# A change to a kernel

A Trainium2 kernel in raw Bass. Each change is traced through the code before it is run; then its result is given, and at the end why.

## The inputs

From the reference program:

~~~python
D_MODEL = 1024
BATCH = 1
SEQ = 256
DEPTH = 1
N_HEADS_A = 8
HEAD_DIM = 64
WIDTH_A = N_HEADS_A * HEAD_DIM
IDX_HEADS = 8
IDX_DIM = 64
TOPK_MAX = 256
N_HEADS_B = 8
WIDTH_B = N_HEADS_B * HEAD_DIM
N_BUCKETS = 32
MAX_DISTANCE = 128
PEER_HEADS = 8
N_KEYS = 128
N_EXPERTS = N_KEYS * N_KEYS
PEER_QDIM = 256
PEER_HALF = PEER_QDIM // 2
PEER_TOPK = 16
Q_BLOCK = 128
TOK_CHUNK = 128
EPS = 1e-6
IN_SPLIT_SIZES = (WIDTH_A, WIDTH_A, WIDTH_A,
                  IDX_HEADS * IDX_DIM, IDX_DIM, IDX_HEADS,
                  WIDTH_B, WIDTH_B, WIDTH_B,
                  D_MODEL, D_MODEL)
IN_WIDTH = 3 * WIDTH_A + IDX_HEADS * IDX_DIM + IDX_DIM + IDX_HEADS + 3 * WIDTH_B + 2 * D_MODEL
N_META = 16
NORM_EPS = 1e-6
SSM_WIDTH = D_MODEL // 2
SSM_GROUP = 16
SSM_GROUPS = SSM_WIDTH // SSM_GROUP
SSM_STATE = 64
ML_WIDTH = D_MODEL
ML_HEADS = 4
ML_HEAD_DIM = ML_WIDTH // ML_HEADS
ML_CHUNK = 64
ML_CONV = 4
ML_QKV_BLOCK = 4
PEER_NKEYS = 128
PEER_HALF_2 = PEER_QDIM // 2
def setup_inputs(seed=0):
    out = dict(first_inputs(seed))
    for name, value in second_inputs(seed + 1).items():
        if name != "x":
            out[name + "_2"] = value
    return out
def setup_inputs(seed=0):
    import zlib
    import numpy as np
    out = dict(_drawn_inputs(seed))
    spreads = {}
    factors = {'b_ada': 3.443,
     'norm1_g': 2.896,
     'norm2_g': 2.737,
     'ssm_a_re_2': 64.0,
     'ssm_a_im_2': 39.536,
     'ssm_log_dt_2': 43.128,
     'ssm_b_re_2': 52.456,
     'ssm_b_im_2': 51.352,
     'ssm_c_re_2': 52.552,
     'ssm_c_im_2': 50.632,
     'ssm_w_glu_2': 11.217,
     'ssm_b_glu_2': 191.916,
     'ml_conv_b_2': 3.104,
     'ml_norm_g_2': 4.787,
     'norm2_g_2': 5.036,
     'final_norm_g_2': 21.984,
     'ml_skip_2': 3.291}
    for name, (base, spread) in spreads.items():
        noise = np.random.default_rng([zlib.crc32(name.encode()), seed]).standard_normal(out[name].shape)
        drawn = base * np.exp(spread * noise) if base else spread * noise
        out[name] = __import__('jax').numpy.asarray(drawn.astype(out[name].dtype))
    for name, factor in factors.items():
        out[name] = (out[name] * factor).astype(out[name].dtype)
    return out
~~~

## The kernel

This version passes the check below. Parts that the changes do not touch are left out, as marked.

~~~python
import math
from contextlib import ExitStack
import numpy as np
import concourse.bass as bass
from concourse import mybir
F32 = mybir.dt.float32
I32 = mybir.dt.int32
U32 = mybir.dt.uint32
ALU = mybir.AluOpType
ACT = mybir.ActivationFunctionType
AX = mybir.AxisListType
P = 128
D = 1024
KD = D // P
TOK = 256
# ... lines 16 to 18 left out
HEADS = 8
# ... lines 20 to 42 left out
ADA_TILES = 6 * KD
ADA_SLOTS = 8
ADA_FIRST = 2 * KD
# ... lines 46 to 101 left out
        self.sem, self.base = sem, CREDIT
    def at(self, n):
        return n + self.base
    def advance(self, n):
        self.base += n
class Chain:
    def __init__(self, eng, steps):
        self.eng, self.steps = eng, steps
# ... lines 110 to 112 left out
    def wait(self):
        self.eng.wait_ge(self.steps.sem, self.steps.base)
    def then(self, ins):
        self(ins)
        self.wait()
# ... lines 118 to 120 left out
    what, at, unit, size = LOADS[n]
# ... lines 122 to 139 left out
def arrived(k, eng, c):
    n = k.at + c
    slot = LOADS[n][2] % HALVES
    eng.wait_ge(k.w_loaded[slot], ARRIVED[n])
# ... lines 144 to 147 left out
def linear_t(k, ntiles, nk, rhs, cols, evac, who="alt", between=None, on_pool=None):
# ... lines 149 to 154 left out
    with nc.Block() as block:
# ... lines 156 to 172 left out
        def emptying(eng, name):
            for j in range(ntiles):
                if mine(j) == name:
                    eng.wait_ge(k.tile_ready.sem, k.tile_ready.at(j + 1))
                    evac(name, j, k.bank[j % BANKS][:, 0:cols]).then_inc(emptied[name].sem, 1)
                    if name == "dve" and between is not None:
                        between(eng, j)
# ... lines 180 to 184 left out
            @block.vector
            def _(dve):
                emptying(dve, "dve")
        if on_pool is not None:
            @block.gpsimd
            def _(pool):
                on_pool(pool)
    k.at += nchunks
    k.tile_ready.advance(ntiles)
    if who == "alt":
        k.act_emptied.advance(ntiles // 2)
        k.dve_emptied.advance(ntiles // 2)
    else:
        emptied[who].advance(ntiles)
def copy_to(k, dst):
    def evac(name, i, ps):
        out = dst[:, bass.ds(i, 1), :].rearrange("p a n -> p (a n)")
        if name == "act":
            return k.nc.scalar.activation(out, ps, ACT.Copy)
# ... lines 204 to 230 stand in the diff
                sp.dma_start(k.x[:, :, META:], args["x_t"]).then_inc(k.x_dma, 16)
                for c in range(ADA_SLOTS):
                    ada_load(k, sp, c)
                sp.wait_ge(k.const_dma, 48)
                while FREED_BY[k.loaded] < 0:
                    load(k, sp, k.loaded)
# ... lines 237 to 260 stand in the diff
            def _(pool):
                pool.memset(k.eps[:, 0:1], EPS)
                pool.memset(k.ones[:, :], 1.0).then_inc(k.probs_ready.sem, 1)
                for n in SIGNALS + PEER_SIGNALS:
                    pool.sem_inc(k.counters[n].sem, CREDIT)
# ... lines 266 to 304 stand in the diff
    nc = k.nc
    FIRST = ADA_FIRST + 20
    def between(dve, i):
        j = ADA_FIRST + 2 * (i // 2)
        ada_column(k, dve, j)
# ... lines 310 to 316 stand in the diff
        @block.sync
        def _(sp):
            refill(k, sp, 5, k.tile_ready, [2, 4, 6, 8, 10])
        @block.tensor
        def _(pe):
            for c in range(4):
                arrived(k, pe, c)
                w = chunk(k, c).rearrange("p (k n) -> p k n", k=KD)
                for tt in range(TT):
                    for kk in range(KD):
                        ins = nc.tensor.matmul(k.bank[2 * c + tt][:, 0:256], k.h[:, kk, tt * P:(tt + 1) * P], w[:, kk, :],
                                               start=kk == 0, stop=kk == KD - 1)
                    ins.then_inc(k.tile_ready.sem, 1)
            arrived(k, pe, 4)
            w = chunk(k, 4).rearrange("p (k n) -> p k n", k=KD)
            pe.wait_ge(k.act_emptied.sem, k.act_emptied.at(1))
            for kk in range(KD):
                ins = nc.tensor.matmul(k.bank[0][:, 0:TOK], w[:, kk, 0:P], k.h[:, kk, 0:TOK],
                                       start=kk == 0, stop=kk == KD - 1)
# ... lines 336 to 343 left out
        def _(act):
            for c in range(4):
                act.wait_ge(k.tile_ready.sem, k.tile_ready.at(2 * c + 1))
                nc.scalar.activation(v[:, 0, c * 256:(c + 1) * 256], k.bank[2 * c][:, 0:256], ACT.Copy)\
                    .then_inc(k.act_emptied.sem, 1)
            act.wait_ge(k.tile_ready.sem, k.tile_ready.at(9))
            nc.scalar.activation(kit[:, :], k.bank[0][:, 0:TOK], ACT.Copy)
# ... lines 351 to 365 left out
        def _(pool):
            pool.wait_ge(k.bias_rows.sem, k.bias_rows.at(HEADS))
            pool.dma_start(k.bias_dram, row).then_inc(k.bias_dma, 16)
            pool.wait_ge(k.bias_dma, 16)
            src = bass.AP(k.bias_dram.tensor, P - 1, [[HEADS * 3 * P - 1, P], [3 * P, HEADS], [1, 2 * P]])
            pool.dma_start(bias1[:, :, :], src).then_inc(k.bias_dma, 16)
# ... lines 372 to 375 left out
def block1_attention(k, pt, v, kit, wi, bias0, bias1, yt):
# ... lines 377 to 383 left out
    with ExitStack() as ctx:
# ... lines 385 to 403 left out
        with nc.Block() as block:
# ... lines 405 to 408 left out
            def _(pe):
# ... lines 410 to 426 left out
                def extra(n):
# ... lines 428 to 431 left out
                    if n % 2 == 0:
                        pe.wait_ge(k.extra_out.sem, k.extra_out.at(j - 1))
# ... lines 434 to 436 left out
                    if n % 2:
                        ins.then_inc(k.extra_tile.sem, 1)
# ... lines 439 to 470 left out
            def _(act):
                def copy(n):
                    act.wait_ge(flipped.sem, flipped.at(n + 1))
                    act.wait_ge(valued.sem, valued.at(n - 1))
                    nc.scalar.activation(prt[:, n % 2, 0:items[n][1] + 1, :].rearrange("p a b -> p (a b)"),
                                         k.bank[2 + n % 2][:, 0:width(n)], ACT.Copy).then_inc(copied.sem, 1)
# ... lines 477 to 494 left out
                for n in range(n_items + 2):
# ... lines 496 to 499 left out
                    if n % 2 == 0 and 2 <= n and n // 2 - 1 < EXTRA:
                        j = n // 2 - 1
                        if j == 0:
                            act.wait_ge(k.bias_dma, 16)
                        act.wait_ge(k.extra_tile.sem, k.extra_tile.at(j + 1))
                        nc.scalar.activation(pt[:, 20 + j, :], k.bank[6 + j % 2][:, 0:TOK], ACT.Copy).then_inc(k.extra_out.sem, 1)
            @block.vector
            def _(dve):
# ... lines 508 to 524 left out
                def top_eight():
                    for tt in range(TT):
                        ch(nc.vector.max(best[:, tt, :], score[:, tt, 0:P * (tt + 1)]))
                    ch.wait()
# ... lines 529 to 531 left out
                    ch.wait()
                def apply_choice():
# ... lines 534 to 539 left out
                    dve.wait_ge(k.bias_dma, 32)
# ... lines 541 to 596 left out
    for sig in (qk, mid, prob, flipped, copied, valued, done):
        sig.advance(n_items)
    for sig in (logit, idx, idx_relu, idx_used):
        sig.advance(n_idx)
    for sig in (k.extra_tile, k.extra_out):
        sig.advance(EXTRA)
    k.at += EXTRA // 2
def merge1(k, pt, yt, merged):
    nc = k.nc
    with ExitStack() as ctx:
        part = ctx.enter_context(nc.sbuf_tensor("part", [P, 4, TOK], F32))
        with nc.Block() as block:
# ... lines 609 to 626 left out
            def _(act):
                for side in range(2):
                    g = pt[:, 20 + 8 * side:28 + 8 * side, :]
                    nc.scalar.activation(g, g, ACT.Sigmoid).then_inc(k.recip_ready.sem, 1)
            @block.vector
            def _(dve):
                ch = Chain(dve, k.dve_step)
                dve.wait_ge(k.recip_ready.sem, k.recip_ready.at(2))
# ... lines 635 to 652 left out
def project_and_square(k, src, gate, sq, root, held=None):
    nc = k.nc
    added, squared, made = k.dve_emptied, k.sq_ready, k.tile_ready
    with nc.Block() as block:
# ... lines 657 to 660 left out
        def _(pe):
            def total(i):
                pe.wait_ge(squared.sem, squared.at(i + 1))
# ... lines 664 to 676 left out
            total(KD - 1).then_inc(k.probs_ready.sem, 1)
        @block.vector
        def _(dve):
            if held is not None:
                gain, inverse = held
# ... lines 682 to 685 left out
                ch.wait()
# ... lines 687 to 694 left out
        def _(act):
            nc.scalar.activation(k.eps[:, 1:2], k.eps[:, 0:1], ACT.Sqrt)
            for i in range(KD):
                act.wait_ge(added.sem, added.at(i + 1))
                nc.scalar.activation(sq[:, i, :], k.x[:, i, META:], ACT.Square).then_inc(squared.sem, 1)
            act.wait_ge(k.probs_ready.sem, k.probs_ready.at(1))
# ... lines 701 to 703 left out
    for sig in (added, squared, made):
        sig.advance(KD)
def peer_layer(k, layer, gelu, gate, gain, shift, out=None):
    nc = k.nc
    T, X = slice(0, GATHERED), slice(GATHERED, P)
# ... lines 709 to 715 left out
    after = [GATES_FROM + g * (NB - GATES_FROM) // NGROUPS for g in range(NGROUPS)]
# ... lines 717 to 722 left out
    with ExitStack() as ctx:
# ... lines 724 to 765 left out
        scaled = k.dve_emptied
# ... lines 767 to 771 left out
        sq = work[:, 0:KD * TOK].rearrange("p (k t) -> p k t", t=TOK)
# ... lines 773 to 777 left out
        both = htok[:, TALL + TOK:TALL + TOK + KD]
# ... lines 779 to 782 left out
        with nc.Block() as block:
            @block.sync
            def _(sp):
# ... lines 786 to 790 left out
                if last:
                    for c in range(0, KD, 2):
                        sp.wait_ge(k.recip_ready.sem, k.recip_ready.at(c + 2))
                        sp.dma_start(out[:, c:c + 2, :], k.h[:, c:c + 2, 0:TOK]).then_inc(k.out_dma, 16)
                    sp.wait_ge(k.out_dma, 16 * KD // 2)
# ... lines 796 to 807 left out
            def _(pe):
                def query(tt, c):
# ... lines 810 to 812 left out
                    pe.wait_ge(k.act_emptied.sem, k.act_emptied.at(NC2 * tt + c - 3))
# ... lines 814 to 819 left out
                def score(tt):
                    arrived(k, pe, PASS * tt + PH)
                    keys = chunk(k, PASS * tt + PH).rearrange("p (c n) -> p c n", n=NKEYS)
                    for q in range(4):
                        pe.wait_ge(k.act_emptied.sem, k.act_emptied.at(NC2 * tt + 4 * q + 4))
# ... lines 825 to 875 left out
                def total_early():
                    if not last:
                        pe.wait_ge(k.squared.sem, k.squared.at(1))
                        for kk in range(KD):
                            total(4, msq, kk, slice(0, META))
                    for kk in range(KD):
                        if kk % 4 == 0:
                            pe.wait_ge(k.squared.sem, k.squared.at(kk // 4 + (1 if last else 2)))
                        ins = total(2, sq, kk, front)
                    ins.then_inc(k.totalled.sem, 1)
                    if not last:
                        for kk in range(KD):
                            pe.wait_ge(k.squared.sem, k.squared.at(kk + 4))
                            ins = total(3, wsq, kk, front)
                        ins.then_inc(k.totalled.sem, 1)
                def total_late():
                    for kk in range(KD):
                        if last:
                            pe.wait_ge(k.squared.sem, k.squared.at(early_squares + kk + 1))
# ... lines 895 to 898 left out
                        pe.wait_ge(k.squared.sem, k.squared.at(early_squares + kk + 1))
# ... lines 900 to 920 left out
                for q in range(3):
                    nc.tensor.matmul(k.bank[5 + q][:, 0:3 * DENSE], zeros[:, 0:P], zeros, start=True, stop=False,
                                     skip_group_check=True)
# ... lines 924 to 931 left out
            def _(act):
                def scores(n):
                    act.wait_ge(k.scored.sem, k.scored.at(n + 1))
                    nc.scalar.activation(s[:, n // 4, 4 * (n % 4):4 * (n % 4) + 4, :].rearrange("p a n -> p (a n)"),
                                         k.bank[4 + n % 4][:, :], ACT.Copy).then_inc(k.keyed.sem, 1)
# ... lines 937 to 945 left out
                def one_hots(g):
# ... lines 947 to 951 left out
                    ch.wait()
# ... lines 953 to 968 left out
                for tt in range(TT):
                    for kk in range(KD if shift is not None else 0):
                        h = k.h[:, kk, tt * P:(tt + 1) * P]
                        act.wait_ge(scaled.sem, scaled.at(KD * tt + kk + 1))
                        nc.scalar.activation(h, h, ACT.Identity, bias=shift[:, kk:kk + 1]).then_inc(normed.sem, 1)
                    for c in range(NC2):
                        act.wait_ge(k.tile_ready.sem, k.tile_ready.at(NC2 * tt + c + 1))
                        nc.scalar.activation(qt[:, c, tt * P:(tt + 1) * P], k.bank[c % 4][:, 0:P], ACT.Copy)\
                            .then_inc(k.act_emptied.sem, 1)
# ... lines 978 to 1010 left out
                def rooted(dst, src):
                    return nc.scalar.activation(dst, src, ACT.Sqrt, bias=k.eps[:, 0:1], scale=1.0 / D)
                nc.scalar.activation(k.eps[:, 1:2], k.eps[:, 0:1], ACT.Sqrt)
                if not last:
                    nc.scalar.activation(msq, meta, ACT.Square).then_inc(k.squared.sem, 1)
                for n in range(2):
                    act.wait_ge(k.joined.sem, k.joined.at(4 * n + 4))
                    nc.scalar.activation(sq[:, 4 * n:4 * n + 4, front], k.x[:, 4 * n:4 * n + 4, META:META + GATHERED], ACT.Square)\
                        .then_inc(k.squared.sem, 1)
                if not last:
                    for i in range(KD):
                        square(wsq, k.x, i, front, g1).then_inc(k.squared.sem, 1)
# ... lines 1023 to 1025 left out
                rooted(root1[:, front], k.bank[2][:, 0:GATHERED]).then_inc(k.rooted.sem, 1)
                if not last:
                    act.wait_ge(k.inverted.sem, k.inverted.at(1))
                    rooted(root2[:, META:META + GATHERED], inv12[:, front]).then_inc(k.rooted.sem, 1)
                for i in range(KD):
# ... lines 1031 to 1035 left out
                    ins.then_inc(k.squared.sem, 1)
                act.wait_ge(k.totalled.sem, k.totalled.at(2 if last else 3))
                rooted(root1[:, back], k.bank[0][:, 0:DENSE]).then_inc(k.rooted.sem, 1)
                if not last:
                    act.wait_ge(k.inverted.sem, k.inverted.at(2))
                    rooted(root2[:, META + GATHERED:], inv12[:, back]).then_inc(k.rooted.sem, 1)
            @block.vector
            def _(dve):
                ch = Chain(dve, k.dve_step)
                def turn(n):
                    if n:
                        ch(nc.vector.tensor_copy(extra[(n - 1) * Q:n * Q, :], acc[X, :]))
                    ch.wait()
# ... lines 1049 to 1220 left out
                def scale_out(cols, n, lead):
# ... lines 1222 to 1234 left out
                    dve.wait_ge(k.rooted.sem, k.rooted.at(2 * n))
# ... lines 1236 to 1271 left out
    for sig in {scaled, normed}:
# ... lines 1273 to 1277 left out
    for sig in (k.shifted, k.exped, k.chosen):
        sig.advance(TT)
    for sig in (k.hots, k.spread, k.gated, k.evicted, k.multiplied):
        sig.advance(NGROUPS)
    for sig in (k.pre, k.geld, k.w_used):
        sig.advance(NB)
    k.weighed.advance(len(mixed))
    for sig in (k.dotted, k.carried, k.paired, k.added):
        sig.advance(NP)
    for sig in (k.listed, k.summed, k.zeroed):
# ... lines 1288 to 1300 left out
def block2_inputs(k, ux, zg, mixed, s5):
# ... lines 1302 to 1307 left out
    with ExitStack() as ctx:
        pw = ctx.enter_context(nc.sbuf_tensor(k.name("s5_pw"), [P, 4, S5G], F32))
        t2 = mixed[:, :, :].rearrange("p a n -> p (a n)").rearrange("p (g m) -> p g m", g=HG)
        with nc.Block() as block:
# ... lines 1312 to 1315 left out
            def _(pe):
                for j in range(NTILES):
# ... lines 1318 to 1320 left out
                    pe.wait_ge(k.act_emptied.sem, k.act_emptied.at(j - BANKS + 1))
# ... lines 1322 to 1331 left out
            def _(act):
                act.wait_ge(k.s5_dma, 48)
                nc.scalar.activation(tmp[:, 0, :], par[:, 2, :], ACT.Exp).then_inc(k.recip_ready.sem, 1)
                for j in range(NTILES):
                    act.wait_ge(k.tile_ready.sem, k.tile_ready.at(j + 1))
                    if j < NUX:
                        nc.scalar.activation(ux[:, j, :], k.bank[j % BANKS][:, 0:TALL], ACT.Copy).then_inc(k.act_emptied.sem, 1)
                    else:
                        nc.scalar.activation(zg[:, j - NUX, :], k.bank[j % BANKS][:, 0:TOK], ACT.Sigmoid)\
                            .then_inc(k.act_emptied.sem, 1)
                    if j == 20:
                        act.wait_ge(k.qk_ready.sem, k.qk_ready.at(1))
                        s5_group_inputs(k, act, s5, mixed, 0)
                    if j == 1:
                        act.wait_ge(k.sq_ready.sem, k.sq_ready.at(1))
                        nc.scalar.activation(phs[:, 1, :], tmp[:, 2, :], ACT.Sin).then_inc(k.recip_ready.sem, 1)
                        nc.scalar.activation(tmp[:, 3, :], tmp[:, 2, :], ACT.Sin, scale=0.5).then_inc(k.recip_ready.sem, 1)
                        nc.scalar.activation(tmp[:, 1, :], tmp[:, 1, :], ACT.Tanh).then_inc(k.recip_ready.sem, 1)
            @block.gpsimd
            def _(pool):
                pool.dma_start(par[:, :, :], k.args["s5_par"]).then_inc(k.s5_dma, 16)
                pool.dma_start(cmat[:, :, :, :], k.args["s5_c"]).then_inc(k.s5_dma, 16)
                pool.dma_start(bm[:, :, :], k.args["s5_b"]).then_inc(k.s5_dma, 16)
                pool.memset(cgrp[:, :, :], 0.0)
            @block.vector
            def _(dve):
# ... lines 1358 to 1361 left out
                dve.wait_ge(k.s5_dma, 48)
                dve.wait_ge(k.recip_ready.sem, k.recip_ready.at(1))
# ... lines 1364 to 1378 left out
                nc.vector.tensor_scalar(T(1), T(1), 0.5, None, ALU.mult).then_inc(k.sq_ready.sem, 1)
                masks()
                dve.wait_ge(k.recip_ready.sem, k.recip_ready.at(4))
# ... lines 1382 to 1415 left out
                ch.wait()
                dve.nop().then_inc(k.qk_ready.sem, 1)
# ... lines 1418 to 1448 left out
def s5_group_inputs(k, act, s5, mixed, ct):
# ... lines 1450 to 1455 left out
        ins = nc.scalar.activation(dst[:, 1, j, S5N:], s5.bm[:, ct, 0:S5N], ACT.Copy, scale=opposite)
    ins.then_inc(k.act_step.sem, 1)
# ... lines 1458 to 1461 left out
def s5_branch(k, ux, mixed, zg, s5):
# ... lines 1463 to 1470 left out
    with nc.Block() as block:
# ... lines 1472 to 1509 left out
        def _(dve):
# ... lines 1511 to 1515 left out
            def scan(g):
                ch.wait()
# ... lines 1518 to 1520 left out
            for g in range(S5G):
# ... lines 1522 to 1530 left out
                ch.wait()
# ... lines 1532 to 1552 left out
    for sig in (bu, bused, scanned, k.tile_ready):
# ... lines 1554 to 1558 left out
def mlstm_buffers(k, ux, s5):
    ml = K()
    wide = s5.rot[:, :, :, :].rearrange("p a g t -> p (a g t)")
    at = [0]
# ... lines 1563 to 1582 left out
    after = ml.bd.rearrange("p m n -> p (m n)")
# ... lines 1584 to 1595 left out
    for kk in range(KD):
        ins = k.nc.tensor.matmul(bank, w[:, kk, (j % 2) * P:(j % 2 + 1) * P], k.h[:, kk, META:], start=kk == 0, stop=kk == KD - 1)
    return ins
def glu_conv(k, mixed, zg, ml):
# ... lines 1600 to 1604 left out
    bank = lambda n: k.bank[n % BANKS][:, 0:TOK]
    with nc.Block() as block:
# ... lines 1607 to 1610 left out
        def _(pool):
            for dst, name in ((ml.wbd, "ml_bd"), (ml.wif, "ml_wif"), (ml.bif, "ml_bif"), (ml.sel, "sel")):
                pool.dma_start(dst, k.args[name]).then_inc(k.ml_dma, 16)
# ... lines 1614 to 1650 left out
        def _(dve):
# ... lines 1652 to 1654 left out
            ch.wait()
            for j in range(3):
# ... lines 1657 to 1660 left out
                ch.wait()
            dve.nop().then_inc(convolved.sem, 1)
# ... lines 1663 to 1669 left out
            dve.wait_ge(k.ml_dma, 64)
# ... lines 1671 to 1683 left out
def mlstm_projections(k, zg, ml):
# ... lines 1685 to 1689 left out
    with nc.Block() as block:
# ... lines 1691 to 1694 left out
        def _(pe):
# ... lines 1696 to 1713 left out
            for j in range(2):
# ... lines 1715 to 1720 left out
                if j == 1:
                    pe.wait_ge(k.extra_out.sem, k.extra_out.at(1))
                gate_tile(k, pe, 0, j, k.bank[3][:, j * TOK:(j + 1) * TOK]).then_inc(k.extra_tile.sem, 1)
            pe.wait_ge(rowed.sem, rowed.at(2))
            pe.wait_ge(k.extra_out.sem, k.extra_out.at(2))
# ... lines 1726 to 1733 left out
        def values(eng, n, copy, sig):
            t0, t1, _ = KEY_TILES[n // 2]
            side = n % 2
            eng.wait_ge(valued.sem, valued.at(n + 1))
            copy(vn[0:t1 - t0, n // 2, side * 512:(side + 1) * 512], k.bank[(5, 6, 7, 0, 1, 2)[n]][0:t1 - t0, :]).then_inc(sig.sem, 1)
        @block.scalar
        def _(act):
            for m in range(0, 3 * KD, 2):
                act.wait_ge(made.sem, made.at(m + 1))
                nc.scalar.activation(qkv[:, m, :], k.bank[m % 4][:, 0:TALL], ACT.Copy).then_inc(by_act.sem, 1)
            act.wait_ge(k.sq_ready.sem, k.sq_ready.at(1))
            nc.scalar.activation(R(3), R(2), ACT.Exp, scale=-1.0).then_inc(k.act_step.sem, 1)
            act.wait_ge(k.act_step.sem, k.act_step.at(1))
            nc.scalar.activation(R(3), R(3), ACT.Ln, bias=1.0).then_inc(k.recip_ready.sem, 1)
            for n in range(0, 6, 2):
                values(act, n, lambda o, i: nc.scalar.activation(o, i, ACT.Copy), by_act)
            for j in range(2):
                act.wait_ge(k.extra_tile.sem, k.extra_tile.at(j + 1))
                nc.scalar.activation(zg[:, 18 + j, :], k.bank[3][:, j * TOK:(j + 1) * TOK], ACT.Copy).then_inc(k.extra_out.sem, 1)
# ... lines 1753 to 1755 left out
        def _(dve):
# ... lines 1757 to 1764 left out
            nc.vector.scalar_tensor_tensor(R(2), R(1), -1.0, R(1), ALU.mult, ALU.max).then_inc(k.sq_ready.sem, 1)
            ch.then(nc.vector.tensor_scalar(R(1), R(1), 0.0, None, ALU.min))
            dve.wait_ge(k.recip_ready.sem, k.recip_ready.at(1))
# ... lines 1768 to 1784 left out
    for sig in (k.extra_tile, k.extra_out, rowed, flipped):
        sig.advance(2)
    for sig in (k.sq_ready, k.recip_ready, k.act_step):
# ... lines 1788 to 1801 left out
def mlstm_heads(k, zg, ml):
# ... lines 1803 to 1806 left out
    raised, gated, squared, rooted, inverted, scaled, turned = (k.tile_ready, k.sq_ready, k.squared, k.rooted, k.inverted,
# ... lines 1808 to 1817 left out
    with nc.Block() as block:
# ... lines 1819 to 1826 left out
        def _(pe):
            def extra(j):
# ... lines 1829 to 1831 left out
                pe.wait_ge(k.extra_out.sem, k.extra_out.at(j - 1))
# ... lines 1833 to 1835 left out
                ins.then_inc(k.extra_tile.sem, 1)
# ... lines 1837 to 1859 left out
            def turn(h):
                pe.wait_ge(scaled.sem, scaled.at(2 * h + 2))
                if h >= 2:
                    pe.wait_ge(k.extra_out.sem, k.extra_out.at(h + 1))
# ... lines 1864 to 1867 left out
                ins.then_inc(turned.sem, 1)
# ... lines 1869 to 1888 left out
        def _(act):
            def gate(j):
                act.wait_ge(k.extra_tile.sem, k.extra_tile.at(j + 1))
                nc.scalar.activation(zg[:, 20 + j, :], k.bank[j % 2][:, 0:TOK], ACT.Copy).then_inc(k.extra_out.sem, 1)
# ... lines 1893 to 1898 left out
            for h in range(MH):
                for tt in range(TT):
                    act.wait_ge(gated.sem, gated.at(2 * h + tt + 1))
                    act.wait_ge(squared.sem, squared.at(2 * h + tt - 1))
                    nc.scalar.activation(square[:, tt, :], hz[:, h, tt, :], ACT.Square, accum_out=root[:, 0, h, tt:tt + 1])\
                        .then_inc(squared.sem, 1)
            act.wait_ge(squared.sem, squared.at(2 * MH))
            nc.scalar.activation(root[:, 1, :, :], root[:, 0, :, :], ACT.Sqrt, bias=k.eps[:, 0:1], scale=1.0 / MDH)\
                .then_inc(rooted.sem, 1)
            gate(1)
            act.wait_ge(inverted.sem, inverted.at(1))
            for h in range(MH):
                for tt in range(TT):
                    nc.scalar.activation(hz[:, h, tt, :], hz[:, h, tt, :], ACT.Copy, scale=root[:, 2, h, tt:tt + 1])\
                        .then_inc(scaled.sem, 1)
                if h >= 2:
                    gate(h)
            act.wait_ge(k.extra_out.sem, k.extra_out.at(EXTRA))
            nc.scalar.activation(zg[:, 18:24, :], zg[:, 18:24, :], ACT.Sigmoid)
        @block.vector
        def _(dve):
            ch = Chain(dve, k.dve_step)
            def mask(h):
                row = k.bank[h // 2][:, (h % 2) * TOK:(h % 2 + 1) * TOK]
# ... lines 1923 to 1951 left out
            dve.wait_ge(rooted.sem, rooted.at(1))
            nc.vector.reciprocal(root[:, 2, :, :], root[:, 1, :, :]).then_inc(inverted.sem, 1)
            for h in range(MH):
                dve.wait_ge(turned.sem, turned.at(h + 1))
                for o in range(2):
                    i = 2 * h + o
                    nc.vector.scalar_tensor_tensor(ht[:, i, :], k.bank[(2, 3, 0, 1)[h]][:, o * TOK:(o + 1) * TOK],
                                                   k.vec("ml_norm_g_2")[:, i:i + 1], skipped[:, i, :], ALU.mult, ALU.add)
    raised.advance(2)
    for sig in (scored, summed, used, valued, turned):
        sig.advance(MH)
    for sig in (masked, decayed, weighed):
        sig.advance(3 * MH)
    for sig in (gated, squared, scaled):
        sig.advance(2 * MH)
    for sig in (rooted, inverted, k.pool_step):
        sig.advance(1)
    for sig in (k.extra_tile, k.extra_out):
# ... lines 1970 to 1976 stand in the diff
def build(nc, args, out, stop=None):
    k = K()
    k.nc, k.args, k.at, k.loaded, k.rows_taken, k.names = nc, args, 0, 0, 0, {}
    def name(n):
        k.names[n] = k.names.get(n, -1) + 1
        return f"{n}_{k.names[n]}"
    k.name = name
    with ExitStack() as ctx:
        sb = lambda n, s, d=F32: ctx.enter_context(nc.sbuf_tensor(n, s, d))
# ... lines 1986 to 1992 stand in the diff
        k.w_loaded = [ctx.enter_context(nc.semaphore(f"w_loaded{i}")) for i in range(HALVES)]
# ... lines 1994 to 2001 stand in the diff
        k.x = sb("x", [P, KD, TALL])
        k.h = sb("h", [P, KD, TALL])
        k.const = sb("const", [P, NCONST])
        k.onehot = sb("onehot", [BUCKETS, 3 * P])
        k.rel = sb("rel", [BUCKETS, HEADS])
        k.ones = sb("ones", [P, P])
        k.eps = sb("eps", [P, 2])
        vecs = sb("vecs", [P, NVEC])
        k.vec = lambda n: vecs[:, VEC[n]]
        k.mod = sb("mod", [P, 6 * KD])
        k.gain = sb("gain", [P, 2, KD])
        k.choice = sb("choice", [P, 3, TOK])
        def done(what):
            return stop == what
        def finish(src):
            with nc.Block() as block:
                @block.sync
                def _(sp):
                    sp.dma_start(out, src).then_inc(k.out_dma, 16)
                    sp.wait_ge(k.out_dma, 16)
# ... lines 2022 to 2028 left out
        with ExitStack() as ctx1:
            sb1 = lambda n, s: ctx1.enter_context(nc.sbuf_tensor(n, s, F32))
            pt = sb1("proj_t", [P, 36, TOK])
            v = sb1("values", [P, TT, D])
            kit = sb1("ki_t", [P, TOK])
            wi = sb1("wi", [P, 16])
            bias0 = sb1("bias0", [P, HEADS, P])
            bias1 = sb1("bias1", [P, HEADS, 2 * P])
            with ExitStack() as ctx2:
                k.ada = ctx2.enter_context(nc.sbuf_tensor("ada", [P, ADA_SLOTS, 2, D], F32))
                k.cond = ctx2.enter_context(nc.sbuf_tensor("cond", [P, D], F32))
                row = pt[:, 20:32, :].rearrange("p a n -> p (a n)").rearrange("p (h n) -> p h n", h=HEADS)
# ... lines 2041 to 2107 left out
def layout(a):
# ... lines 2109 to 2120 left out
    put("in1", np.concatenate([part(0), part(1), part(3), part(6), part(7)], 1))
    put("in1g", np.concatenate([part(9), part(10)], 1))
    put("v1", np.concatenate([part(2), part(8)], 1))
    ki = dense[first("ki")].reshape(P, KD, 256)
    for at, i in ((0, 4), (64, 4), (128, 5)):
        ki[:, :, at:at + part(i).shape[1]] = part(i).reshape(KD, P, -1).transpose(1, 0, 2)
# ... lines 2127 to 2132 left out
    for s, wq, keys, u, v in (("1", "peer_wq", "peer_sub_keys", "peer_u", "peer_v"),
                              ("2", "peer_w_q_2", "peer_sub_keys_2", "peer_u_2", "peer_v_2")):
        put("wq" + s, a[wq][0])
        dense[first("keys" + s)] = a[keys][0].reshape(2 * PH, NKEYS, P).transpose(2, 0, 1).reshape(P, CHUNK)
        tables["ut" + s] = np.ascontiguousarray(a[u][0].reshape(NKEYS, P, KD, P).transpose(0, 3, 2, 1)).reshape(NKEYS, P, D)
        tables["uv" + s] = np.concatenate([a[u][0], a[v][0]], 1)
    w = a["w_in_2"][0]
    put("in2", np.concatenate([w[:, 0:1536], w[:, 2560:3584], w[:, 1536:2560]], 1))
    put("in2g", w[:, 3584:3840])
    put("in2h", w[:, 3840:])
    put("glu", a["ssm_w_glu_2"][0])
    put("ssmout", a["w_ssm_out_2"][0])
    put("mlout", a["w_ml_out_2"][0])
    put("out2", a["w_out_2"][0])
    vecs = np.empty((P, NVEC), np.float32)
    for n, s in VEC.items():
        vecs[:, s] = a[n].reshape(-1, P).T
    twice = lambda x: np.concatenate([x, x], 0)
    def apart(x):
        y = np.zeros(x.shape[:-1] + (SIDE + MH,), np.float32)
        y[..., 0:MH], y[..., SIDE:] = x[..., 0:MH], x[..., MH:]
        return y
# ... lines 2155 to 2161 stand in the diff
        "x_t": np.ascontiguousarray(a["x"][0].T.reshape(KD, P, TOK).transpose(1, 0, 2)),
        "meta_t": np.ascontiguousarray(a["meta_tokens_2"].T.reshape(KD, P, META).transpose(1, 0, 2)),
        "const": constants(),
        "onehot": buckets(),
        "rel_bias": a["rel_bias"],
        "s5_par": np.ascontiguousarray(twice(np.stack(
            [a["ssm_a_re_2"][0].T, a["ssm_a_im_2"][0].T, np.broadcast_to(a["ssm_log_dt_2"][0][None], (S5N, S5G))], 1))),
        "s5_c": np.ascontiguousarray(twice(np.stack(
            [a["ssm_c_re_2"][0].transpose(2, 0, 1), a["ssm_c_im_2"][0].transpose(2, 0, 1)], 1))),
        "s5_b": np.ascontiguousarray(b.reshape(4, P, 2 * S5N).transpose(1, 0, 2)),
        "ml_bd": np.ascontiguousarray(np.stack([a[n][0].reshape(KD, P, 4) for n in ("ml_wq_2", "ml_wk_2", "ml_wv_2")])
                                      .reshape(3 * KD, P, 4).transpose(1, 0, 2)),
        "ml_wif": apart(a["ml_w_if_2"][0].reshape(3 * KD, P, 2 * MH).transpose(1, 0, 2)),
        "ml_bif": apart(a["ml_b_if_2"][0].reshape(1, 2 * MH)).T.copy(),
        "sel": np.ascontiguousarray(np.broadcast_to(np.eye(MH, dtype=np.float32)[:, :, None], (MH, MH, P))),
    }
def kernel(**inputs):
    import concourse.bacc as bacc
    from concourse.bass_utils import run_bass_kernel_spmd
    nc = bacc.Bacc("TRN2", target_bir_lowering=False, num_devices=1)
    arrays = layout(inputs)
    args = {n: nc.dram_tensor(f"in_{n}", x.shape, F32, kind="ExternalInput").ap() for n, x in arrays.items()}
    out = nc.dram_tensor("out", (P, KD, TOK), F32, kind="ExternalOutput").ap()
    build(nc, args, out)
    r = run_bass_kernel_spmd(nc, [{f"in_{n}": x for n, x in arrays.items()}], core_ids=[0])
    return np.ascontiguousarray(r.results[0]["out"].transpose(1, 0, 2).reshape(D, TOK).T)[None]
~~~

## The check

Each version is built for the chip and then run in the instruction-level simulator with its race detector on. The run must end, and the outputs must be finite and agree with the reference within bounds. A version can fail by a data race, a semaphore race, a deadlock, NaN or inf, wrong values, a read of memory that it has not written, or a refusal by the build. The simulator fills memory that was never written with NaN and refuses most reads of bytes that still belong to an earlier tile.

## Change 1, to the kernel above

~~~diff
--- before.py
+++ after.py
@@ -204,27 +204,32 @@
         return k.nc.vector.tensor_copy(out, ps)
     return evac
 def ada_load(k, eng, c):
-    eng.dma_start(k.ada[:, c % ADA_SLOTS, :, :], k.args["ada"][:, 2 * c:2 * c + 2, :])\
-        .then_inc(k.ada_loaded[c] if c < ADA_SLOTS else k.ada_more[c % ADA_SLOTS], 16)
+    if c < ADA_SLOTS:
+        eng.dma_start(k.ada[:, c, :, :], k.args["ada_rows"][:, c, :, :]).then_inc(k.ada_loaded[c], 16)
+    else:
+        eng.dma_start(k.ada[:, c % ADA_SLOTS, :, :], k.args["ada"][:, 2 * (c - ADA_SLOTS):2 * (c - ADA_SLOTS) + 2, :])\
+            .then_inc(k.ada_more[c % ADA_SLOTS], 16)
 def ada_column(k, dve, j):
     c = j // 2
     if j % 2 == 0:
-        if c < ADA_SLOTS:
-            dve.wait_ge(k.ada_loaded[c], 16)
-        else:
-            dve.wait_ge(k.ada_more[c % ADA_SLOTS], 16 * (c // ADA_SLOTS))
+        dve.wait_ge(k.ada_more[c % ADA_SLOTS], 16 * (c // ADA_SLOTS))
     w = k.ada[:, c % ADA_SLOTS, j % 2, :]
     k.nc.vector.tensor_tensor_reduce(w, w, k.cond[:, :], 1.0, 0.0, ALU.mult, ALU.add, k.mod[:, j:j + 1])\
         .then_inc(k.ada_done.sem, 1)
 def ada_finish(k, dve, ch, j0, j1):
-    dve.wait_ge(k.ada_done.sem, k.ada_done.at(j1))
+    dve.wait_ge(k.ada_done.sem, k.ada_done.at(j1 - ADA_FIRST))
     ch.then(k.nc.vector.tensor_tensor(k.mod[:, j0:j1], k.mod[:, j0:j1], k.vec("b_ada")[:, j0:j1], ALU.add))
 def opening(k, vecs, row, rel):
     nc, args = k.nc, k.args
     with ExitStack() as ctx:
         sq = ctx.enter_context(nc.sbuf_tensor(k.name("sq"), [P, KD, TOK], F32))
         rs = ctx.enter_context(nc.sbuf_tensor(k.name("rs"), [P, 2, TOK], F32))
+        c_col = ctx.enter_context(nc.sbuf_tensor("cond_col", [P, KD], F32))
+        wide = ctx.enter_context(nc.sbuf_tensor("cond_wide", [P, KD, 32], F32))
+        modrow = ctx.enter_context(nc.sbuf_tensor("mod_row", [P, 512], F32))
         x = k.x[:, :, META:]
+        rows_after = {1: (0, 1), 2: (2, 3), 3: (4, 5), 4: (6, 7)}
+        streamed, laid, turned = k.extra_tile, k.extra_out, k.turned
         with nc.Block() as block:
             @block.sync
             def _(sp):
@@ -237,24 +242,30 @@
                     k.loaded += 1
             @block.scalar
             def _(act):
+                act.dma_start(c_col[:, :], args["c_col"]).then_inc(k.c_dma, 16)
                 act.dma_start(k.cond[:, :], bass.AP(args["c_row"].tensor, 0, [[0, P], [1, D]])).then_inc(k.cond_dma, 16)
                 act.dma_start(k.onehot[:, :], args["onehot"]).then_inc(k.cond_dma, 16)
                 act.dma_start(k.rel[:, :], args["rel_bias"]).then_inc(k.cond_dma, 16)
                 act.dma_start(vecs[:, :], args["vecs"]).then_inc(k.const_dma, 16)
                 act.dma_start(k.const[:, :], args["const"]).then_inc(k.const_dma, 16)
                 act.dma_start(k.x[:, :, 0:META], args["meta_t"]).then_inc(k.const_dma, 16)
+                act.wait_ge(k.c_dma, 16)
+                nc.scalar.activation(wide[:, :, :], c_col[:, :].unsqueeze(2).broadcast_to([P, KD, 32]), ACT.Silu)\
+                    .then_inc(k.act_step.sem, 1)
                 act.wait_ge(k.cond_dma, 48)
-                nc.scalar.activation(k.cond[:, :], k.cond[:, :], ACT.Silu).then_inc(k.act_step.sem, 1)
+                nc.scalar.activation(k.cond[:, :], k.cond[:, :], ACT.Silu)
                 nc.scalar.activation(rel[:, :, :], k.rel[:, :].unsqueeze(2).broadcast_to([BUCKETS, HEADS, P]), ACT.Copy)\
                     .then_inc(k.qk_ready.sem, 1)
                 act.wait_ge(k.recip_ready.sem, k.recip_ready.at(1))
                 nc.scalar.activation(rs[:, 0, :], rs[:, 1, :], ACT.Sqrt).then_inc(k.act_emptied.sem, 1)
                 for h in range(HEADS):
                     act.wait_ge(k.trans_ready.sem, k.trans_ready.at(h + 1))
-                    nc.scalar.activation(row[:, h, :], k.bank[1 + h % 7][:, 0:3 * P], ACT.Copy).then_inc(k.bias_rows.sem, 1)
+                    nc.scalar.activation(row[:, h, :], k.bank[1 + h % 6][:, 0:3 * P], ACT.Copy).then_inc(k.bias_rows.sem, 1)
+                act.wait_ge(streamed.sem, streamed.at(1))
+                nc.scalar.activation(modrow[:, :], k.bank[7][:, :], ACT.Copy).then_inc(laid.sem, 1)
                 act.wait_ge(k.sq_ready.sem, k.sq_ready.at(2))
                 act.wait_ge(k.weights_ready.sem, k.weights_ready.at(1))
-                for kk in range(KD):
+                for kk in range(KD // 2):
                     nc.scalar.activation(k.h[:, kk, 0:TOK], sq[:, kk, :], ACT.Identity,
                                          scale=k.gain[:, 0, kk:kk + 1], bias=k.mod[:, kk:kk + 1])
             @block.gpsimd
@@ -266,39 +277,61 @@
             @block.tensor
             def _(pe):
                 pe.wait_ge(k.probs_ready.sem, k.probs_ready.at(1))
-                pe.wait_ge(k.sq_ready.sem, k.sq_ready.at(1))
-                for kk in range(KD):
-                    ins = nc.tensor.matmul(k.bank[0][:, 0:TOK], k.ones[:, :], sq[:, kk, :], start=kk == 0, stop=kk == KD - 1)
-                ins.then_inc(k.tile_ready.sem, 1)
-                pe.wait_ge(k.qk_ready.sem, k.qk_ready.at(1))
-                for h in range(HEADS):
-                    pe.wait_ge(k.bias_rows.sem, k.bias_rows.at(h - 6))
-                    nc.tensor.matmul(k.bank[1 + h % 7][:, 0:3 * P], rel[:, h, :], k.onehot[:, :], start=True, stop=True)\
-                        .then_inc(k.trans_ready.sem, 1)
+                pe.wait_ge(k.act_step.sem, k.act_step.at(1))
+                for c in range(KD):
+                    pe.wait_ge(k.ada_loaded[c], 16)
+                    w = k.ada[:, c, :, :].rearrange("p a n -> p (a n)")
+                    for i in range(4):
+                        ins = nc.tensor.matmul(k.bank[7][32 * i:32 * i + 32, :], wide[:, c, :], w[:, 512 * i:512 * (i + 1)],
+                                               start=c == 0, stop=c == KD - 1, skip_group_check=True)
+                    ins.then_inc(k.ada_used.sem, 1)
+                    if c == 1:
+                        pe.wait_ge(k.sq_ready.sem, k.sq_ready.at(1))
+                        for kk in range(KD):
+                            ins = nc.tensor.matmul(k.bank[0][:, 0:TOK], k.ones[:, :], sq[:, kk, :],
+                                                   start=kk == 0, stop=kk == KD - 1)
+                        ins.then_inc(k.tile_ready.sem, 1)
+                        pe.wait_ge(k.qk_ready.sem, k.qk_ready.at(1))
+                    for h in rows_after.get(c, ()):
+                        pe.wait_ge(k.bias_rows.sem, k.bias_rows.at(h - 5))
+                        nc.tensor.matmul(k.bank[1 + h % 6][:, 0:3 * P], rel[:, h, :], k.onehot[:, :], start=True, stop=True)\
+                            .then_inc(k.trans_ready.sem, 1)
+                nc.tensor.nop().then_inc(streamed.sem, 1)
+                pe.wait_ge(k.bias_rows.sem, k.bias_rows.at(HEADS))
+                pe.wait_ge(laid.sem, laid.at(1))
+                for b in range(4):
+                    for i in range(4):
+                        ins = nc.tensor.matmul(k.bank[1 + i][:, 2 * b:2 * b + 2], modrow[32 * i:32 * i + 1, b * P:(b + 1) * P],
+                                               k.ones[32 * i:32 * i + 1, 0:2], start=True, stop=True)
+                ins.then_inc(turned.sem, 1)
             @block.vector
             def _(dve):
                 ch = Chain(dve, k.dve_step)
                 dve.wait_ge(k.x_dma, 16)
                 nc.vector.tensor_tensor(sq[:, :, :], x, x, ALU.mult).then_inc(k.sq_ready.sem, 1)
-                dve.wait_ge(k.act_step.sem, k.act_step.at(1))
-                for j in range(4):
-                    ada_column(k, dve, j)
                 dve.wait_ge(k.tile_ready.sem, k.tile_ready.at(1))
                 ch.then(nc.vector.tensor_scalar(rs[:, 0, :], k.bank[0][:, 0:TOK], 1.0 / D, EPS, ALU.mult, ALU.add))
                 nc.vector.reciprocal(rs[:, 1, :], rs[:, 0, :]).then_inc(k.recip_ready.sem, 1)
-                for j in range(4, 8):
-                    ada_column(k, dve, j)
                 dve.wait_ge(k.act_emptied.sem, k.act_emptied.at(1))
                 nc.vector.tensor_tensor(sq[:, :, :], x, rs[:, 0:1, :].broadcast_to([P, KD, TOK]), ALU.mult)\
                     .then_inc(k.sq_ready.sem, 1)
-                for j in range(8, ADA_FIRST):
-                    ada_column(k, dve, j)
                 dve.wait_ge(k.const_dma, 48)
-                ada_finish(k, dve, ch, 0, ADA_FIRST)
+                dve.wait_ge(turned.sem, turned.at(1))
+                for i in range(4):
+                    ch(nc.vector.tensor_tensor(k.mod[:, 4 * i:4 * i + 4],
+                                               k.bank[1 + i][:, 0:8].rearrange("p (b n) -> p b n", n=2)[:, :, 0],
+                                               k.vec("b_ada")[:, 4 * i:4 * i + 4], ALU.add))
+                ch.wait()
                 nc.vector.scalar_tensor_tensor(k.gain[:, 0, :], k.mod[:, KD:2 * KD], 1.0, k.vec("norm1_g"), ALU.add, ALU.mult)\
                     .then_inc(k.weights_ready.sem, 1)
+                dve.wait_ge(k.sq_ready.sem, k.sq_ready.at(2))
+                dve.wait_ge(k.weights_ready.sem, k.weights_ready.at(1))
+                for kk in range(KD // 2, KD):
+                    nc.vector.tensor_scalar(k.h[:, kk, 0:TOK], sq[:, kk, :], k.gain[:, 0, kk:kk + 1], k.mod[:, kk:kk + 1],
+                                            ALU.mult, ALU.add)
     k.sq_ready.advance(2)
-    for sig in (k.act_step, k.recip_ready, k.act_emptied, k.weights_ready, k.probs_ready, k.tile_ready, k.qk_ready):
+    for sig in (k.act_step, k.recip_ready, k.act_emptied, k.weights_ready, k.probs_ready, k.tile_ready, k.qk_ready,
+                streamed, laid, turned):
         sig.advance(1)
     k.trans_ready.advance(HEADS)
 def block1_projections(k, pt, v, kit, wi, row, bias1):
@@ -310,7 +343,10 @@
         ada_column(k, dve, j + 1)
     def on_pool(pool):
         for c in range(ADA_SLOTS, ADA_TILES // 2):
-            pool.wait_ge(k.ada_done.sem, k.ada_done.at(2 * (c - ADA_SLOTS) + 2))
+            if c < 2 * ADA_SLOTS:
+                pool.wait_ge(k.ada_used.sem, k.ada_used.at(c - ADA_SLOTS + 1))
+            else:
+                pool.wait_ge(k.ada_done.sem, k.ada_done.at(2 * (c - 2 * ADA_SLOTS) + 2))
             ada_load(k, pool, c)
     linear_t(k, 20, KD, lambda kk: k.h[:, kk, 0:TOK], TOK, copy_to(k, pt), between=between, on_pool=on_pool)
     with nc.Block() as block:
@@ -1970,7 +2006,7 @@
         sig.advance(EXTRA)
     k.at += EXTRA // 2
 SIGNALS = ("w_used", "tile_ready", "act_emptied", "dve_emptied", "dve_step", "act_step", "pool_step", "sq_ready",
-           "recip_ready", "qk_ready", "weights_ready", "probs_ready", "trans_ready", "ada_done", "bias_rows", "extra_tile", "extra_out", "squared", "rooted", "inverted", "scaled", "turned")
+           "recip_ready", "qk_ready", "weights_ready", "probs_ready", "trans_ready", "ada_done", "bias_rows", "extra_tile", "extra_out", "squared", "rooted", "inverted", "scaled", "turned", "ada_used")
 PEER_SIGNALS = ("scored", "keyed", "flipped", "copied", "shifted", "exped", "chosen", "hots", "gated", "evicted",
                 "multiplied", "spread", "pre", "geld", "weighed", "dotted", "carried", "paired", "added", "listed", "summed", "zeroed",
                 "joined", "landed", "totalled", "dense_squared")
@@ -1986,7 +2022,7 @@
         k.counters = {n: Signal(ctx.enter_context(nc.semaphore(n))) for n in SIGNALS + PEER_SIGNALS}
         (k.w_used, k.tile_ready, k.act_emptied, k.dve_emptied, k.dve_step, k.act_step, k.pool_step, k.sq_ready,
          k.recip_ready, k.qk_ready, k.weights_ready, k.probs_ready, k.trans_ready, k.ada_done, k.bias_rows, k.extra_tile, k.extra_out, k.squared, k.rooted, k.inverted,
-         k.scaled, k.turned) = (k.counters[n] for n in SIGNALS)
+         k.scaled, k.turned, k.ada_used) = (k.counters[n] for n in SIGNALS)
         (k.scored, k.keyed, k.flipped, k.copied, k.shifted, k.exped, k.chosen, k.hots, k.gated, k.evicted,
          k.multiplied, k.spread, k.pre, k.geld, k.weighed, k.dotted, k.carried, k.paired, k.added, k.listed, k.summed,
          k.zeroed, k.joined, k.landed, k.totalled, k.dense_squared) = (k.counters[n] for n in PEER_SIGNALS)
@@ -1994,8 +2030,8 @@
         k.ada_loaded = [ctx.enter_context(nc.semaphore(f"ada_loaded{i}")) for i in range(ADA_SLOTS)]
         k.ada_more = [ctx.enter_context(nc.semaphore(f"ada_more{i}")) for i in range(ADA_SLOTS)]
         k.row_dma = [ctx.enter_context(nc.semaphore(f"row_dma{i}")) for i in range(BUFFERS)]
-        k.cond_dma, k.const_dma, k.x_dma, k.bias_dma, k.s5_dma, k.ml_dma, k.out_dma = (
-            ctx.enter_context(nc.semaphore(n)) for n in ("cond_dma", "const_dma", "x_dma", "bias_dma", "s5_dma", "ml_dma", "out_dma"))
+        k.c_dma, k.cond_dma, k.const_dma, k.x_dma, k.bias_dma, k.s5_dma, k.ml_dma, k.out_dma = (
+            ctx.enter_context(nc.semaphore(n)) for n in ("c_dma", "cond_dma", "const_dma", "x_dma", "bias_dma", "s5_dma", "ml_dma", "out_dma"))
         k.bank = [ctx.enter_context(nc.psum_tensor(f"bank{i}", [P, 512], F32)) for i in range(BANKS)]
         k.bias_dram = nc.dram_tensor("bias_rows", (P, HEADS, 3 * P), F32, kind="Internal").ap()
         k.ring = sb("ring", [P, HALVES, D])
@@ -2155,7 +2191,9 @@
     b = np.concatenate([a["ssm_b_re_2"][0].transpose(0, 2, 1), a["ssm_b_im_2"][0].transpose(0, 2, 1)], 2)
     return {
         "dense": dense,
-        "ada": np.ascontiguousarray(a["w_ada"][0].T.reshape(ADA_TILES, P, D).transpose(1, 0, 2)),
+        "ada": np.ascontiguousarray(a["w_ada"][0].T.reshape(ADA_TILES, P, D).transpose(1, 0, 2)[:, ADA_FIRST:]),
+        "ada_rows": np.ascontiguousarray(a["w_ada"][0][:, 0:ADA_FIRST * P].reshape(KD, P, 2, D).transpose(1, 0, 2, 3)),
+        "c_col": np.ascontiguousarray(a["c"].reshape(KD, P).T),
         "c_row": np.ascontiguousarray(a["c"].reshape(1, D)),
         **tables,
         "vecs": vecs,
~~~

### Trace

1. Diff inventory.
- `ada_load` and `ada_column`: chunks 0..7 come from `ada_rows` into `k.ada` slots 0..7, and later chunks from a shorter `ada` with index `c - ADA_SLOTS`.
- `ada_finish`: the count becomes `at(j1 - ADA_FIRST)`.
- `opening`: adds `cond_col`, `cond_wide` and `mod_row` in SBUF, and aliases `extra_tile`, `extra_out` and `turned`.
- ScalarE: loads `c_col`, applies Silu into `wide`, drops the increment on `k.cond`, moves bias rows to banks 1..6, copies bank 7 to `modrow`, and makes half of `k.h`.
- TensorE: streams 8 chunks into bank 7, interleaves the norm sum and bias rows, issues a nop that signals `streamed`, then transposes into banks 1..4.
- VectorE: drops 16 columns, adds `b_ada` from PSUM, and makes `k.h` 4..7.
- `on_pool`: waits on `ada_used` for c = 8..15.
- The rest adds the semaphores `ada_used` and `c_dma`, and the arrays `ada_rows` and `c_col`.

2. Are the new arrays laid out correctly? `w_ada[:, 0:2048]` reshaped to (8, 128, 2, 1024) and transposed gives [p, c, a, n], that is row 128c+p and column 1024a+n. `c_col[p, c]` is c[128c+p]. The contraction of `wide[:, c, :]` (128 × 32) with `w[:, 512i:512i+512]` over c = 0..7 gives output columns 512i onward, repeated on 32 partitions. The shapes match the slot of 2·1024 elements.
The remaining `ada` has 32 tiles. c = 8 reads 0:2, c = 15 reads 14:16 and c = 23 reads 30:32, so every slice is in bounds.

3. Column counts in the later code. `between` starts at j = 16, so c = 8 and the wait is `ada_more[0]` at 16·1. Column j = 32 gives c = 16, slot 0, wait 32. c = 23 gives slot 7, wait 32.
`ada_done` no longer receives the first 16 increments. `at(j1 - ADA_FIRST)` and `at(2*(c-16)+2)` both subtract them: c = 16 needs 2 and c = 23 needs 16. A `between` pass of 10 pairs supplies 20. The counts agree.

4. Does losing the increment on `k.cond` leave a reader unordered? The only readers are the `ada_column` calls, and none remain in the opening block. The next call is in `linear_t`, a later block. `act_step` still gets exactly one increment, from `wide`, and TensorE waits for `at(1)`; it is advanced by 1. The `c_dma` wait for 16 precedes the read of `c_col`.

5. TensorE, first chunk. It waits for `act_step` 1 and `ada_loaded[0]` 16. Four matmuls go to bank 7 at partitions 0, 32, 64 and 96, with `start=True`. The zero region on trn2 is bank × written quadrant (PSUM — Partial Sum Buffer), so i = 1 does not clear i = 0. Chunks 1..7 accumulate. M = 32 fills each quadrant exactly, and N = 512 fp32 is one bank. All four use the same 128 rows, so no row-tile collision arises.

6. Interleaving at c = 1. `sq_ready` 1 comes from VectorE's square, with no dependence on TensorE. Bank 0 receives the sum. `qk_ready` 1 comes after `cond_dma` 48, which covers `onehot`.
Rows: c = 1 writes h = 0,1 to banks 1,2; c = 3 writes h = 4,5 to banks 5,6; c = 4 writes h = 6,7 to banks 1,2 and waits for `bias_rows` 1 and 2. Does ScalarE reach row 0 by then? It waits on `recip_ready`, which follows `tile_ready` from c = 1. It does, so no cycle forms. Bank 7 is never a bias-row bank now.

7. End of the stream. At c = 7 the last matmul carries `ins.then_inc(k.ada_used.sem, 1)`. Next is `nc.tensor.nop().then_inc(streamed.sem, 1)`. ScalarE does `act.wait_ge(streamed.sem, streamed.at(1))` and then reads `k.bank[7][:, :]`.
Does the nop's increment mean the matmuls have completed? No wait on `ada_used` stands between them. The PSUM page of the Trainium skill shows this same sequence, matmul, then nop with an increment, then a reader, and calls it unsafe: the sequencer waits only for dispatch, so the increment can fire with the matmul in flight.

8. Could another wait of ScalarE cover it? Before the copy it waits for `trans_ready` 1..8. The eighth bias matmul is issued after c = 4. Since matmuls complete in order, that proves chunks 0..4 done, and says nothing of c = 5, 6, 7, twelve writes to bank 7.
`ada_used` is waited only by the pool in the next block. The bank copy and these twelve writes touch the same bank and quadrants with no completion edge. The kernel's own `dve.nop()` uses that are shown follow `ch.wait()`, which supplies completion; this nop has none.

9. Row-to-column step. TensorE waits for `bias_rows` 8 and `laid` 1, so banks 1..6 are emptied and `modrow` is written. `modrow[32i:32i+1, b*P:(b+1)*P]` against ones (1 × 2) gives [128, 2] in bank 1+i, columns 2b:2b+2. Each row tile keeps its own bank, and starts at 0, 32, 64, 96 are legal. Later `start` flags in a bank clear bits, not data. `turned` sits on the last matmul, and completion is in order, so it covers all 16.

10. VectorE reads one PSUM tensor per add; `[:, :, 0]` picks columns 0, 2, 4, 6, giving mod columns 4i+b, as intended. `b_ada` is covered by `const_dma` 48. `ch.wait()` precedes the gain, and `weights_ready` covers both engines' later reads. The two engines write disjoint kk halves of `k.h`. `sq_ready` 2 is waited by both.

11. Credits and slots. `ada_used` is in SIGNALS and so receives CREDIT. `streamed`, `laid` and `turned` are advanced by 1. Pool for c = 8 waits `ada_used` 1 and for c = 15 waits 8; eight increments exist. SBUF growth in the opening is 32 + 1024 + 2048 bytes; the total cannot be formed from the printed lines.

12. Weighing. Layout, counts, banks and slot reuse hold. The one access left open is ScalarE's copy of bank 7, ordered only by a trailing nop that is no completion signal. The forecast is a data race there, ahead of any wrong value it might cause. The residual doubt is whether the simulator treats a TensorE nop as completing after the matmuls before it, or the builder adds such an edge.

Verdict before the run: it fails with a data race (chance of passing: 27 in 100).

### Result

The version failed with a data race.

~~~text
PsumBankConflict: PSUM bank conflict (core 0): Activation READ(bank7) and the earlier PE WRITE(bank7) both use PSUM bank 7, partitions 0-31, and nothing orders them: the earlier instruction is PE instruction #45 and engine Activation is only synchronized with PE instructions through #36.
Prior Instruction I-225 :  PE Matmult wait:S[ada_loaded7]>=16 out=[dt.float32@bank7_set:[[512, 32], [1, 512]]] in=[dt.float32@ada_set+14336:[[16384, 128], [1, 512]], dt.float32@cond_wide_set+224:[[256, 128], [1, 32]]] start_tensor_calc=False stop_tensor_calc=True tile_size=(128, 32) tile_position=(0, 0) 
Current Instruction I-99 : ACT Activation wait:S[extra_tile]>=9 out=[dt.float32@mod_row_set:[[512, 128], [1, 512]]] in=[dt.float32@bank7_set:[[512, 128], [1, 512]], 0, 1, 0] func=ActivationFunctionType.Copy  update:S[extra_out]++1
~~~

## Trying a fix

Step 7 found this fault. PE instruction #45 is a chunk 7 matmul, which waits `ada_loaded7`; ACT I-99 waits only for `extra_tile` 9, the nop's `streamed`, leaving it synchronized through #36. The copy needs a completion increment, and the eighth `ada_used` increment already provides one.

~~~diff
--- before.py
+++ after.py
@@ -230,5 +230,5 @@
         x = k.x[:, :, META:]
         rows_after = {1: (0, 1), 2: (2, 3), 3: (4, 5), 4: (6, 7)}
-        streamed, laid, turned = k.extra_tile, k.extra_out, k.turned
+        laid, turned = k.extra_out, k.turned
         with nc.Block() as block:
             @block.sync
@@ -262,5 +262,5 @@
                     act.wait_ge(k.trans_ready.sem, k.trans_ready.at(h + 1))
                     nc.scalar.activation(row[:, h, :], k.bank[1 + h % 6][:, 0:3 * P], ACT.Copy).then_inc(k.bias_rows.sem, 1)
-                act.wait_ge(streamed.sem, streamed.at(1))
+                act.wait_ge(k.ada_used.sem, k.ada_used.at(KD))
                 nc.scalar.activation(modrow[:, :], k.bank[7][:, :], ACT.Copy).then_inc(laid.sem, 1)
                 act.wait_ge(k.sq_ready.sem, k.sq_ready.at(2))
@@ -297,5 +297,4 @@
                         nc.tensor.matmul(k.bank[1 + h % 6][:, 0:3 * P], rel[:, h, :], k.onehot[:, :], start=True, stop=True)\
                             .then_inc(k.trans_ready.sem, 1)
-                nc.tensor.nop().then_inc(streamed.sem, 1)
                 pe.wait_ge(k.bias_rows.sem, k.bias_rows.at(HEADS))
                 pe.wait_ge(laid.sem, laid.at(1))
@@ -332,5 +331,5 @@
     k.sq_ready.advance(2)
     for sig in (k.act_step, k.recip_ready, k.act_emptied, k.weights_ready, k.probs_ready, k.tile_ready, k.qk_ready,
-                streamed, laid, turned):
+                laid, turned):
         sig.advance(1)
     k.trans_ready.advance(HEADS)
~~~

The eighth increment of `ada_used` sits on the last chunk 7 matmul, and matmuls complete in order, so `at(KD)`, CREDIT plus eight, covers every write to bank 7. TensorE needs nothing from this copy before that matmul, so no cycle forms. `extra_tile` loses both its increment and its advance, and the base of `ada_used` stays put for the pool. The residual risk is a fault hidden behind this one, such as in the row-to-column matmuls or the pool's slot reuse. Chance of passing: 84 in 100.

The patched version passed the check.

The run confirms that waiting for `ada_used` at `KD` orders the bank 7 copy after the stream, and that no further fault shows in the check; the patched version was not run on a chip. The patch cures the fault and gives up no overlap or part of the change, since the copy needs all eight chunks. A wait by TensorE for `ada_used` at `KD` before the nop would be another place to mend; it was not run. The run tested the four hunks only together.

## Why change 1 failed

The deciding rule is the PSUM page's in the Trainium skill: a nop is a sequencer instruction, so its increment marks dispatch of the matmuls before it, not their completion. Before the change bank 7 held one bias row in this block, and its matmul carried the `trans_ready` increment itself. A chip would be harmed too when the accesses overlap: `PSUM_COLLISION` with wrong read data, or a stale partial sum.

The trace in hindsight. Steps 7 and 8 decided it and hold: the first found the nop without a completion wait, the second the "twelve writes to bank 7" that no other wait of ScalarE covers. Counted over TensorE's matmuls, those twelve are instructions 37 to 48.

Step 12's doubt is settled for the simulator: neither it nor the builder supplies a completion edge for a TensorE nop. The patched version keeps the layout, column counts, slot reuse and transposes of steps 2 to 6 and 9 to 11, and its pass supports them in the simulator. Step 4's claim of "only readers" touched left-out lines, and step 11 left the space total open for the same reason.

To carry over. When a change signals the end of a matmul stream to another engine, check that the signal rests on completion of the last matmul, as does an increment on that matmul itself or on a later matmul, one on a drain, or one on a nop that follows a wait for the matmul's own increment. With a bare trailing nop, count which matmuls the reader's other waits really cover.
